# A change to a kernel

A Trainium2 kernel in Tile. Each change is traced through the code before it is run; then its result is given, and at the end why.

## The inputs

From the reference program:

~~~python
D_MODEL = 2048
BATCH = 1
SEQ = 256
DEPTH = 2
HEAD_DIM = 128
SGU_GROUPS = 8
SGU_CHUNK = 128
SGU_WIDTH = SGU_GROUPS * HEAD_DIM
NSA_HEADS = 8
NSA_KV_GROUPS = 2
NSA_REP = NSA_HEADS // NSA_KV_GROUPS
NSA_WIDTH = NSA_HEADS * HEAD_DIM
KV_WIDTH = NSA_KV_GROUPS * HEAD_DIM
CMP_LEN = 32
CMP_STRIDE = 16
SLC_LEN = 64
SLC_TOP_N = 16
WINDOW = 512
Q_BLOCK = 128
N_BRANCH = 3
FORCE_SCORE = 1e9
EVEN_IN_WIDTH = 2 * SGU_WIDTH + NSA_WIDTH + 6 * KV_WIDTH + N_BRANCH * NSA_HEADS
EVEN_MIX_WIDTH = SGU_WIDTH + NSA_WIDTH
CONV_WIDTH = D_MODEL
CONV_K = 3
D_FF = -(-8 * D_MODEL // (3 * 256)) * 256
N_EVEN = (DEPTH + 1) // 2
N_ODD = DEPTH // 2
EPS = 1e-6
NEG = -1e30
kernel_name = 'hybrid_sgu_nsa_shortconv_trunk'
_drawn_inputs = setup_inputs
def setup_inputs(seed: int = 0) -> dict:
    key = jax.random.key(seed)
    ks = jax.random.split(key, 24)
    nrm = lambda k, shape, fan_in: jax.random.normal(k, shape, jnp.float32) * fan_in ** -0.5
    gain = lambda k, shape: 1.0 + 0.1 * jax.random.normal(k, shape, jnp.float32)
    return {
        'x': jax.random.normal(ks[0], (BATCH, SEQ, D_MODEL), jnp.float32),
        'norm_mix': gain(ks[1], (DEPTH, D_MODEL)),
        'norm_ffn': gain(ks[2], (DEPTH, D_MODEL)),
        'norm_f': gain(ks[3], (D_MODEL,)),
        'w_in_ab': nrm(ks[4], (N_EVEN, D_MODEL, EVEN_IN_WIDTH), D_MODEL),
        'w_out_ab': nrm(ks[5], (N_EVEN, EVEN_MIX_WIDTH, D_MODEL), EVEN_MIX_WIDTH),
        'sgu_w': nrm(ks[6], (N_EVEN, SGU_GROUPS, SGU_CHUNK, SGU_CHUNK), SGU_CHUNK),
        'sgu_b': gain(ks[7], (N_EVEN, SGU_GROUPS, SGU_CHUNK)),
        'sgu_g': gain(ks[8], (N_EVEN, SGU_GROUPS, HEAD_DIM)),
        'cmp_pe_k': 0.1 * jax.random.normal(ks[9], (N_EVEN, CMP_LEN, HEAD_DIM), jnp.float32),
        'cmp_w1_k': nrm(ks[10], (N_EVEN, CMP_LEN, HEAD_DIM, HEAD_DIM), CMP_LEN * HEAD_DIM),
        'cmp_w2_k': nrm(ks[11], (N_EVEN, HEAD_DIM, HEAD_DIM), HEAD_DIM),
        'cmp_pe_v': 0.1 * jax.random.normal(ks[12], (N_EVEN, CMP_LEN, HEAD_DIM), jnp.float32),
        'cmp_w1_v': nrm(ks[13], (N_EVEN, CMP_LEN, HEAD_DIM, HEAD_DIM), CMP_LEN * HEAD_DIM),
        'cmp_w2_v': nrm(ks[14], (N_EVEN, HEAD_DIM, HEAD_DIM), HEAD_DIM),
        'w_in_c': nrm(ks[15], (N_ODD, D_MODEL, 3 * CONV_WIDTH), D_MODEL),
        'conv_w': nrm(ks[16], (N_ODD, CONV_K, CONV_WIDTH), CONV_K),
        'w_out_c': nrm(ks[17], (N_ODD, CONV_WIDTH, D_MODEL), CONV_WIDTH),
        'w_gate': nrm(ks[18], (DEPTH, D_MODEL, D_FF), D_MODEL),
        'w_up': nrm(ks[19], (DEPTH, D_MODEL, D_FF), D_MODEL),
        'w_down': nrm(ks[20], (DEPTH, D_FF, D_MODEL), D_FF),
    }
def setup_inputs(seed=0):
    import zlib
    import numpy as np
    out = dict(_drawn_inputs(seed))
    spreads = {}
    factors = {'cmp_pe_k': 8.0}
    for name, (base, spread) in spreads.items():
        noise = np.random.default_rng([zlib.crc32(name.encode()), seed]).standard_normal(out[name].shape)
        drawn = base * np.exp(spread * noise) if base else spread * noise
        out[name] = __import__('jax').numpy.asarray(drawn.astype(out[name].dtype))
    for name, factor in factors.items():
        out[name] = (out[name] * factor).astype(out[name].dtype)
    return out
~~~

## The kernel

This version passes the check below. Parts that the changes do not touch are left out, as marked.

~~~python
from contextlib import ExitStack
import concourse.bass as bass
import concourse.tile as tile
from concourse import mybir
from concourse.masks import make_identity
from concourse._compat import with_exitstack
F32 = mybir.dt.float32
BF16 = mybir.dt.bfloat16
F32R = mybir.dt.float32r
AF = mybir.ActivationFunctionType
ALU = mybir.AluOpType
AX = mybir.AxisListType
P = 128
S = 256
MT = 2
D = 2048
KT = D // P
DFF = 5632
FKT = DFF // P
NW = 512
EPS = 1e-6
HEADS = 8
GELU_A = 0.7978845608028654
GELU_B = 0.044715
NEG = -1e30
RAWS = 6
MORE = 2
TS = 2
LATE_PAD = 32
AHEAD = 3
# ... lines 31 to 46 stand in the diff
        self.ring, self.slot = [(parts, i) for i in range(AHEAD + 1)], 0
        self.sums = None
        self.raw_plan, self.units = [], []
        self.raw, self.hl, self.home = {}, {}, {}
        self.loaded = self.split_to = 0
        self.free = [raws] * RAWS
        self.soon = {}
        self.hooks = {}
        self.at_unit = 0
        self.turn = 0
    def plan(self, ap):
        self.raw_plan.append(ap)
        return len(self.raw_plan) - 1
    def bank(self, key):
        return self.psum[key in FREE].tile([P, NW], F32, name="pm" if key in FREE else "pg")
    def widen(self, pool):
        self.ring.insert(self.slot, (pool, len(self.ring)))
        self.sums = pool
        self.free += [pool] * MORE
    def gemm(self, w, groups, n0, src, done, tail=0, between=None):
        chunk = {"ps": None, "done": done}
        for gi, g in enumerate(groups):
            k0, gk = g if isinstance(g, tuple) else (g, 4)
            for k in range(k0, k0 + gk, 2):
                ri = self.plan(w[k * P:(k + 2) * P, n0:n0 + NW].rearrange("(k p) n -> p k n", p=P))
                self.units.append({"raw": ri, "k0": k, "src": src, "chunk": chunk, "frees": 1, "first": gi == 0 and k == k0,
                                   "last": gi == len(groups) - 1 and k == k0 + gk - 2, "tail": 0})
            if between and gi < len(groups) - 1:
                ap, use = between.pop(0)
                self.units.append({"raw": self.plan(ap), "use": use, "frees": 1})
        if tail:
            self.units[-tail]["tail"] = tail
    def block(self, ws, form, src, begun, summed, done):
        order, pattern = form
        first = len(self.units)
        chunk = {"banks": {}, "uses": {}}
        queue = {"n": [], "s": []}
        for kp, seven in order:
            k0 = 2 * kp
            wk = [w[(kb + k0) * P:(kb + k0 + 2) * P, n0:n0 + NW].rearrange("(k p) n -> p k n", p=P) for w, kb, n0 in ws]
            def t(k, m, k0=k0):
                return lambda: src.tile(k0 + k, m)
            def s(i, kp=kp):
                return lambda: src.sum(kp, i)
            if not seven:
                for n in range(2):
                    queue["n"].append((wk[n], {"frees": 1, "mms": [(k, t(k, m), BANK[n][m]) for m in range(MT)
                                                                    for k in range(2)]}))
            else:
                queue["s"].append((wk, t, s))
                queue["s"].extend([None] * 3)
        for c in pattern.replace(" ", ""):
            item = queue[c].pop(0)
            if c == "n":
# ... lines 101 to 124 left out
                chunk["uses"].setdefault(key, []).append((len(self.units), x))
            self.units.append(u)
        assert not queue["n"] and not queue["s"]
        self.on(last_sum, lambda: summed(0, chunk["banks"]))
        self.on(last_sum + 1, lambda: summed(1, chunk["banks"]))
        end = len(self.units)
        self.soon[end - 1] = lambda: done(0, chunk["banks"])
        self.soon[end] = lambda: done(1, chunk["banks"])
        for u, fn in begun:
            self.on(first + u, fn)
    def on(self, unit, fn, *args):
        self.hooks.setdefault(unit, []).append(lambda: fn(*args))
    def at(self, delay, fn):
        self.hooks.setdefault(self.at_unit + delay, []).append(fn)
    def load(self):
        while self.free and self.loaded < len(self.raw_plan):
            ap = self.raw_plan[self.loaded]
            pool = self.free.pop(0)
            t = pool.tile([P, 2 * NW], F32, name="raw", bufs=RAWS if pool is self.raws else MORE)
            v = t.rearrange("p (k n) -> p k n", n=NW)
            if isinstance(ap, tuple):
                (wa, wb), ts = ap
                ts.append(self.sums.tile([P, 3, NW], F32, name="ts", bufs=TS))
                self.nc.sync.dma_start(out=ts[0][:, 0], in_=wa[:, 0])
                self.nc.sync.dma_start(out=ts[0][:, 1], in_=wb[:, 1])
                for k in range(2):
                    self.nc.gpsimd.dma_start(out=ts[0][:, k], in_=wb[:, 0], accum_op=ALU.add)
                self.nc.sync.dma_start(out=v[:, 1], in_=wb[:, 1])
            else:
                self.nc.sync.dma_start(out=t.rearrange("p (k n) -> p k n", n=ap.shape[-1]), in_=ap)
            self.raw[self.loaded] = v
            self.home[self.loaded] = pool
            self.loaded += 1
    def split(self, pieces=None):
        i = self.split_to
        u = self.units[i]
        nc = self.nc
        if u.get("prep"):
            u["prep"]()
        w = u.get("w", 2)
        src = u["ts"][0][:, u["at"]:u["at"] + w] if "ts" in u else self.raw[u["raw"]]
        pool, k = self.ring[self.slot]
        self.slot = (self.slot + 1) % len(self.ring)
        hv = pool.tile([P, 2, NW], F32R, name=f"wh{k}")
        lv = pool.tile([P, 2, NW], F32R, name=f"wl{k}")
        for ks in pieces or (slice(0, w),):
            nc.scalar.activation(hv[:, ks], src[:, ks], AF.Copy)
            if "then" in u:
                u["then"]()
            nc.vector.tensor_sub(lv[:, ks], src[:, ks], hv[:, ks].bitcast(F32))
        self.hl[i] = (hv, lv)
        self.split_to += 1
        if "frees" in u:
            self.free.append(self.home[u["raw"]])
# ... lines 179 to 185 stand in the diff
        c = u["chunk"]
        if "mms" in u:
            for x, (j, op, key) in enumerate(u["mms"]):
                uses = c["uses"][key]
                if uses[0] == (i, x):
                    c["banks"][key] = self.bank(key)
                ps = c["banks"][key]
                xh, xl = op()
                nc.tensor.matmul(ps, xh, hv[:, j, :], start=uses[0] == (i, x), stop=False)
                nc.tensor.matmul(ps, xh, lv[:, j, :], start=False, stop=False)
# ... lines 196 to 202 stand in the diff
                nc.tensor.matmul(ps[m], xh, hv[:, k, :], start=u["first"] and k == 0, stop=False)
                nc.tensor.matmul(ps[m], xh, lv[:, k, :], start=False, stop=False)
                nc.tensor.matmul(ps[m], xl, hv[:, k, :], start=False, stop=u["last"] and k == 1)
    def ahead(self, i):
        while self.split_to < min(len(self.units), i + 1 + min(len(self.ring) - 1, 2 + i // 8)):
            self.split()
    def after(self, i):
        for fn in self.hooks.pop(i, []):
            fn()
    def run(self):
        n = len(self.units)
        i = 0
        while i < n:
            self.at_unit = i
            u = self.units[i]
            c = u.get("chunk")
            if c is None:
                u["use"](*self.hl[i])
                self.ahead(i)
                self.after(i)
                i += 1
                continue
            if u.get("first"):
                c["ps"] = [self.bank(k) for k in BANK[self.turn]]
                self.turn ^= 1
            if u.get("tail"):
                for j in range(i, i + u["tail"]):
                    while self.split_to <= j:
                        self.split()
                for m in range(MT):
                    for j in range(i, i + u["tail"]):
                        self.multiply(j, [m])
# ... lines 235 to 246 stand in the diff
            if u.get("last"):
                c["done"](c["ps"])
            self.after(i)
            i += 1
        while self.hooks:
            self.at_unit = min(self.hooks)
            for fn in self.hooks.pop(self.at_unit):
                fn()
@with_exitstack
def trunk(ctx: ExitStack, tc: tile.TileContext, x, norm_mix, norm_ffn, norm_f, w_in_ab, w_out_ab, sgu_w, sgu_b,
          sgu_g, cmp_pe_k, cmp_w1_k, cmp_w2_k, cmp_pe_v, cmp_w1_v, cmp_w2_v, w_in_c, conv_w, w_out_c, w_gate,
          w_up, w_down, out):
    nc = tc.nc
    ctx.enter_context(tc.manual_schedule())
    const = ctx.enter_context(tc.tile_pool(name="const", bufs=1))
    raws = ctx.enter_context(tc.tile_pool(name="raws", bufs=3))
    parts = ctx.enter_context(tc.tile_pool(name="parts", bufs=1))
    acts = ctx.enter_context(tc.tile_pool(name="acts", bufs=1))
    yp = ctx.enter_context(tc.tile_pool(name="yp", bufs=1))
    small = ctx.enter_context(tc.tile_pool(name="small", bufs=2))
    psg = ctx.enter_context(tc.tile_pool(name="psg", bufs=4, space=bass.MemoryType.PSUM))
    psm = ctx.enter_context(tc.tile_pool(name="psm", bufs=4, space=bass.MemoryType.PSUM))
    st = Stream(nc, raws, parts, (psg, psm))
    def bank():
        return st.bank(P1)
    h = acts.tile([P, MT, D], F32, name="h")
    a_h = acts.tile([P, KT, S], F32R, name="a_h")
    a_l = acts.tile([P, KT, S], F32R, name="a_l")
    row0 = const.tile([16, P], F32, name="row0")
    xt = x[0].rearrange("(m p) d -> p m d", p=P)
    def x_load(eng, c):
        eng.dma_start(out=h[:, :, c * S:(c + 1) * S], in_=xt[:, :, c * S:(c + 1) * S])
    ident = const.tile([P, P], F32, name="ident")
    make_identity(nc, ident)
    mhalf = const.tile([P, 8], F32, name="mhalf")
    nc.gpsimd.memset(mhalf, -0.5)
    def fold(n):
        t = const.tile([2 * n, n], F32, name=f"fold{n}")
        nc.gpsimd.memset(t, 0.0)
        for base in (0, -n):
            nc.gpsimd.affine_select(out=t, in_=t, compare_op=ALU.not_equal, fill=1.0, base=base, pattern=[[-1, n]],
                                    channel_multiplier=1)
        return t
    fold60, fold48 = fold(30), fold(24)
    gains = const.tile([P, 120], F32, name="gains")
    peT = const.tile([P, 64], F32, name="peT")
    g_mix = [gains[:, 0:16], gains[:, 16:32]]
    g_ffn = [gains[:, 32:48], gains[:, 48:64]]
    g_conv = [gains[:, 64 + 16 * j:80 + 16 * j] for j in range(3)]
    g_sgub = gains[:, 112:120]
    def rest_loads():
        t = tok.tile([P, MT, NW], F32, name="tk")
        rows, pes = t[:104, 0, :P], t[:64, 1, :P]
        rest.extend((rows, pes))
        nc.scalar.dma_start(out=rows[0:16], in_=norm_mix[1].rearrange("(k p) -> k p", p=P))
        nc.scalar.dma_start(out=rows[16:48], in_=norm_ffn.rearrange("l (k p) -> (l k) p", p=P))
        nc.scalar.dma_start(out=rows[48:96], in_=conv_w.rearrange("o j (k p) -> (o j k) p", p=P))
        nc.scalar.dma_start(out=rows[96:104], in_=sgu_b[0])
        nc.scalar.dma_start(out=pes[0:32], in_=cmp_pe_k[0])
        nc.scalar.dma_start(out=pes[32:64], in_=cmp_pe_v[0])
    rest = []
    def rest_T():
        rows, pes = rest
        t = bank()
        nc.tensor.transpose(t[:, :104], rows, ident[:104, :104])
        nc.tensor.transpose(t[:, 104:168], pes, ident[:64, :64])
        nc.vector.tensor_copy(gains[:, 16:], t[:, :104])
        nc.vector.tensor_copy(peT, t[:, 104:168])
    def transposed_bank(src, c):
        t = bank()
        for k in range(2):
            for m in range(MT):
                nc.tensor.transpose(t[:, k * S + m * P:k * S + (m + 1) * P], src[:, m, c + k * P:c + (k + 1) * P], ident)
        return t.rearrange("p (k s) -> p k s", s=S)
    def transposed(src, c0):
        return [transposed_bank(src, c0 + 2 * b * P) for b in range(2)]
    def split_T(banks, dst, kt0, gain):
        dh, dl = dst
        for b, t in enumerate(banks):
            k0 = kt0 + 2 * b
            if gain is None:
                nc.scalar.activation(dh[:, k0:k0 + 2, :], t, AF.Copy)
                nc.vector.tensor_sub(dl[:, k0:k0 + 2, :], t, dh[:, k0:k0 + 2, :].bitcast(F32))
            else:
                gs = [gain[:, k0 + k:k0 + k + 1] for k in range(2)]
                for k, g in enumerate(gs):
                    nc.scalar.activation(dh[:, k0 + k, :], t[:, k, :], AF.Copy, scale=g)
                for k, g in enumerate(gs):
                    nc.vector.scalar_tensor_tensor(dl[:, k0 + k, :], t[:, k, :], g, dh[:, k0 + k, :].bitcast(F32),
                                                   op0=ALU.mult, op1=ALU.subtract)
    def square_sum(src, into):
        j = small.tile([P, NW], BF16, name="junk", bufs=1)
        nc.scalar.activation(j, src, AF.Square, accum_out=into)
    def rsqrt_mean(ss, n, width, name, r=None):
        v = small.tile([P, width], F32, name="v_" + name)
        nc.vector.tensor_scalar(v, ss, 1.0 / n, EPS, op0=ALU.mult, op1=ALU.add)
        if r is None:
            r = const.tile([P, width], F32, name="r_" + name)
        nc.gpsimd.tensor_tensor(r, v, mhalf[:, :width], op=ALU.pow)
        return r
    def row_scale(ssp, name, r=None):
        ss = small.tile([P, MT], F32, name="ss")
        nc.vector.tensor_reduce(ss, ssp, axis=AX.X, op=ALU.add)
        return rsqrt_mean(ss, D, MT, name, r)
    R = {}
# ... lines 352 to 358 stand in the diff
        a = xs[:, :4]
        if gain is not None:
            for k in range(2):
                nc.scalar.activation(a[:, 2 * k:2 * k + 2], src[:, 2 * k:2 * k + 2], AF.Copy,
                                     scale=gain[:, 2 * kp + k:2 * kp + k + 1])
        elif src.space == bass.MemoryType.PSUM:
            nc.scalar.activation(a, src, AF.Copy)
        else:
            a = src
        v = a.rearrange("p (k m) c -> p k (m c)", k=2)
        nc.vector.tensor_sub(xs[:, 4:6], a[:, 0:2], a[:, 1:4:2])
# ... lines 370 to 380 stand in the diff
        st.at(1, lambda: x_split(t, dst, kp, gain))
    def open_late():
        next_region()
        pool = late["pool"] = region("late")
        pool.tile([P, LATE_PAD], F32, name="pad")
# ... lines 386 to 397 stand in the diff
            late["g"], late["u"] = g, u
            nc.scalar.activation(g[:, 0], b[P1], AF.Copy)
            return
        g, u = late["g"], late["u"]
        nc.vector.tensor_sub(u[:, 0], b[P6], g[:, 0])
        nc.vector.tensor_sub(g[:, 1], b[P7], u[:, 0])
        nc.vector.tensor_sub(u[:, 1], b[P5], g[:, 1])
        nc.vector.tensor_add(u[:, 0], b[P5], u[:, 0])
    R = {}
    def norm_from(name, gain):
        ssp = const.tile([P, MT, 4], F32, name="ssp_" + name)
        def squares(c, m):
            square_sum(h[:, m, c * NW:(c + 1) * NW], ssp[:, m, c:c + 1])
        def pair(kp):
            x_pair(h, kp * S, src_a, kp, gain)
        def scale():
            R[name] = row_scale(ssp, name)
        return squares, pair, scale
    def add_to_h(n2, squares=None):
        c0 = 2 * n2 * NW
        def sums(part, b):
            summed(part, b)
            if part:
                for n, t in enumerate((late["g"], late["u"])):
                    hs = h[:, :, c0 + n * NW:c0 + (n + 1) * NW]
                    nc.vector.tensor_add(hs, hs, t)
        def done(n, b):
            for m in range(MT):
                hs = h[:, m, c0 + n * NW:c0 + (n + 1) * NW]
                nc.vector.tensor_add(hs, b[BANK[n][m]], hs)
            if squares:
                st.at(1, lambda: [squares(2 * n2 + n, m) for m in range(MT)])
        return sums, done
    stage = ExitStack()
    def region(name, bufs=1):
        return stage.enter_context(tc.tile_pool(name=name, bufs=bufs, reuse_waits="tile"))
    def next_region():
        stage.close()
    mix = region("mix")
    tok = region("tok", 2)
    att = region("att", 2)
    xv = region("xv", 2)
    ssx = const.tile([P, MT, 4], F32, name="ssp_x")
    r0, r0q, r0h = (const.tile([P, MT], F32, name=n) for n in ("r_x", "r0q", "r0h"))
    def x_squares(c, m):
        square_sum(h[:, m, c * NW:(c + 1) * NW], ssx[:, m, c:c + 1])
    def x_scale():
        row_scale(ssx, "x", r0)
        nc.vector.tensor_scalar_mul(r0q, r0, float(P) ** -0.5)
        nc.vector.tensor_scalar_mul(r0h, r0, 0.5)
    def x_tiles(b):
        split_T([transposed_bank(h, b * S)], (a_h, a_l), 2 * b, g_mix[0])
    NC = 15
    dist, cbias, cmask = [], [], []
# ... lines 452 to 483 left out
    src_a, src_x = Operand(a_h, a_l), Operand()
# ... lines 485 to 487 left out
    def to_tok(ps, scale, width=NW):
        t = tok.tile([P, MT, NW], F32, name="tk")
        for m in range(MT):
            nc.scalar.activation(t[:, m, :width], ps[m][:, :width], AF.Copy, scale=scale[:, m:m + 1])
        return t
    xc, hid = {}, {}
    def done_cmp(ps):
        x_scale()
        t = []
        def later(i):
# ... lines 498 to 505 left out
            nc.scalar.activation(xc[i][:, :, 0], w, AF.Copy)
# ... lines 507 to 525 left out
    def cmp_gelu(i, hv):
        t = bank()[:, :2 * NC]
        nc.tensor.matmul(t, hv, fold60, start=True, stop=True)
        v = small.tile([P, 2 * NC], F32, name="hw")
        nc.vector.tensor_copy(v, t)
        q = small.tile([P, 2 * NC], F32, name="hq")
# ... lines 532 to 567 left out
    def done_kv(br):
        def done(ps):
            t = tok.tile([P, MT, NW], F32, name="tk")
            kv[br] = mix.tile([P, MT, S], F32, name=f"kv{br}")
            for m in range(MT):
                nc.scalar.activation(t[:, m, :S], ps[m][:, :S], AF.Copy, scale=r0[:, m:m + 1])
                nc.scalar.activation(kv[br][:, m], ps[m][:, S:], AF.Copy, scale=r0[:, m:m + 1])
            def later():
                b = bank()
                for g in range(2):
                    for m in range(MT):
                        nc.tensor.transpose(b[:, g * S + m * P:g * S + (m + 1) * P], t[:, m, g * P:(g + 1) * P], ident)
                nc.vector.tensor_copy(kT[:, :, br, :], b.rearrange("p (g s) -> p g s", s=S))
            st.at(1, later)
        return done
# ... lines 583 to 587 left out
    def gate_split():
        t = xv.tile([P, 4 * S], F32R, name="xv")[:, :KT * 48].rearrange("p (k a n) -> p k a n", a=2, n=24)
        nc.scalar.activation(t[:, :, 0], wg[0], AF.Copy)
        nc.vector.tensor_sub(t[:, :, 1], wg[0], t[:, :, 0].bitcast(F32))
        wg.append(t)
    def gate_part(q):
        if q == 0:
            wg.append(bank())
        for kt in range(4 * q, 4 * q + 4):
            for xs in (a_h, a_l):
                nc.tensor.matmul(wg[2][:48, :S], wg[1][:, kt].rearrange("p a n -> p (a n)"), xs[:, kt],
                                 start=kt == 0 and xs is a_h, stop=kt == KT - 1 and xs is a_l)
# ... lines 600 to 611 left out
    def done_q(g):
        def done(ps):
# ... lines 614 to 618 left out
        return done
    pT = {}
    prob = {}
    def scores(hd, qt):
# ... lines 623 to 629 left out
        mx = small.tile([P, 2], F32, name="mx")
        nc.vector.tensor_reduce(mx, s[:, :, :n], axis=AX.X, op=ALU.max, negate=True)
        st.at(1, lambda: exponents(hd, qt, s, mx))
    def exponents(hd, qt, s, mx):
        n = (qt + 1) * P
        sm = small.tile([P, 2], F32, name="sm")
# ... lines 636 to 638 left out
    def weigh(hd, qt, s, sm):
        n = (qt + 1) * P
        cf = small.tile([P, 2], F32, name="cf")
# ... lines 642 to 646 left out
    def probs_T(hd, qt):
        g, nb = hd // 4, qt + 1
        if hd % 4 == 0:
            pT[g, qt] = att.tile([P, 2, nb, 4, P], F32, name=f"pT{qt}", bufs=1)
        s = prob.pop((hd, qt))
        t = bank()
        tv = t[:, :2 * nb * P].rearrange("p (b k q) -> p b k q", b=2, k=nb)
        for b in range(2):
            for k in range(nb):
                nc.tensor.transpose(tv[:, b, k], s[:, b, k * P:(k + 1) * P], ident)
        nc.scalar.activation(pT[g, qt][:, :, :, hd % 4, :], tv, AF.Copy)
    def compressed(g, qt):
# ... lines 659 to 664 left out
        mx = small.tile([P, 4], F32, name="cmx")
# ... lines 666 to 671 left out
    def weigh_compressed(g, qt, s):
        nc.vector.tensor_mul(s, s, cmask[qt][:, 4 * g:4 * g + 4])
        sm = small.tile([P, 4], F32, name="csm")
# ... lines 675 to 680 left out
    def compressed_T(g, qt):
        t = bank()
        nc.tensor.transpose(t[:, :P], csp[(2 * g + qt) % 2].rearrange("p r n -> p (r n)"), ident)
# ... lines 684 to 686 left out
    def values(g, qt):
        o = bank()
        p, first = pT.pop((g, qt)), True
        if src_x.h is None:
            second_operand()
        y_h, y_l = src_x.h, src_x.l
# ... lines 693 to 700 left out
        nc.scalar.activation(y_h[:, hs, qs], ov, AF.Copy)
# ... lines 702 to 714 left out
    def spatial_weights():
        for b in range(2):
            t = bank()
            for g in range(4):
                nc.tensor.transpose(t[:, g * P:(g + 1) * P], sw[:, 4 * b + g], ident)
            nc.scalar.activation(wT[:, 4 * b:4 * b + 4], t.rearrange("p (g t) -> p g t", t=P), AF.Copy)
    ssv = const.tile([P, MT, 8], F32, name="ssv")
    rv = const.tile([P, MT, 8], F32, name="rv")
    def done_v(c):
        gs = slice(4 * c, 4 * c + 4)
        def done(ps):
# ... lines 726 to 733 left out
        def norm(j):
            nc.vector.tensor_reduce(ssv[:, :, gs], j.rearrange("p m (g c) -> p m g c", c=P), axis=AX.X, op=ALU.add)
            v = small.tile([P, MT, 4], F32, name="v_v")
# ... lines 737 to 743 left out
                vs = vg[c][:, m, k * P:(k + 1) * P]
                nc.vector.scalar_tensor_tensor(vs, vs, rv[:, m, g:g + 1], sg_b[:, g * P:(g + 1) * P], op0=ALU.mult,
                                               op1=ALU.mult)
        return done
    def done_u(c):
        sp = []
        def spatial():
            for b in range(2):
                t = bank()
                for k in range(2):
                    g = 4 * c + 2 * b + k
                    kk = 2 * b + k
                    nc.tensor.matmul(t[:, k * S:(k + 1) * S], wT[:, g], vg[c][:, :, kk * P:(kk + 1) * P], start=True,
                                     stop=True)
                sp.append(t)
        def done(ps):
            t = tok.tile([P, MT, NW], F32, name="tk")
            for m in range(MT):
                nc.scalar.activation(t[:, m], ps[m], AF.Gelu_apprx_tanh, scale=r0[:, m:m + 1])
            spatial()
            st.at(1, lambda: gated(t))
        def gated(t):
            for b in range(2):
                for k in range(2):
                    g = 4 * c + 2 * b + k
                    us = t[:, :, (2 * b + k) * P:(2 * b + k + 1) * P]
                    nc.vector.scalar_tensor_tensor(us, sp[b][:, k * S:(k + 1) * S].rearrange("p (m c) -> p m c", m=MT),
                                                   g_sgub[:, g:g + 1], us, op0=ALU.add, op1=ALU.mult)
            st.at(2, lambda: split_T(transposed(t, 0), (src_x.h, src_x.l), 4 * c, None))
        return done
    cmp_units = [cmp_hidden(i, q) for i in range(2) for q in range(4)]
    st.gemm(win, [(0, 2), (2, 2), (4, 2), (6, 2), 8, 12], 3072, src_a, done_cmp)
    st.gemm(win, G4, 3584, src_a, done_kv(0))
    st.gemm(win, G4, 4096, src_a, done_kv(1), between=cmp_units)
    st.gemm(win, G4, 2048, src_a, done_q(0), between=cmp_units)
    st.gemm(win, G4, 2560, src_a, done_q(1), between=cmp_units)
    st.gemm(win, G4, 1024, src_a, done_v(0))
    st.gemm(win, G4, 1536, src_a, done_v(1))
    st.gemm(win, G4, 0, src_a, done_u(0))
    st.gemm(win, G4, 512, src_a, done_u(1))
    on = st.on
    for u in range(6):
        on(u, x_tiles, u + 2)
    for u in range(8):
        on(min(u, 6), x_squares, u // 2, u % 2)
    on(3, rest_loads)
    on(9, mix_loads)
    on(6, masks)
    on(7, rest_T)
    on(10, gate_load)
    on(14, gate_split)
    for q in range(4):
        on(16 + q, gate_part, q)
    on(24, spatial_weights)
# ... lines 798 to 804 stand in the diff
        def done(ps):
            if c == 0:
                open_late()
            for m in range(MT):
                hs = h[:, m, c * NW:(c + 1) * NW]
                nc.vector.tensor_add(hs, ps[m], hs)
                squares(c, m)
            st.at(1, lambda: pair(2 * c))
            st.at(1 if c < 3 else 2, lambda: pair(2 * c + 1))
            if c == 3:
                st.at(3, scale)
# ... lines 816 to 821 stand in the diff
            for c in range(c0, c0 + nb):
                def done(n, b, c=c, kb=4 * c0):
                    g, u = late["g"], late["u"]
                    for m in range(MT):
                        t = (g, u)[n][:, m]
                        nc.vector.tensor_add(t, b[BANK[n][m]], t)
                    def later():
                        for m in range(MT):
                            r = R[rname][:, m:m + 1]
                            if n == 0:
                                nc.scalar.activation(g[:, m], g[:, m], AF.Silu, scale=r)
                            else:
                                nc.vector.scalar_tensor_tensor(g[:, m], u[:, m], r, g[:, m], op0=ALU.mult, op1=ALU.mult)
# ... lines 835 to 841 stand in the diff
                begun[:] = [(2, lambda p=pairs: p(0)), (3, lambda p=pairs: p(1))]
            last = part == len(PARTS) - 1
            for n2 in range(2):
                if last and layer == 1 and n2 == 1:
# ... lines 846 to 852 stand in the diff
        def begin(n2):
            k = 4 * n2
            if n2 == 0:
                return [(1, lambda: (pair(0), pair(1))), (2, lambda: (pair(2), pair(3)))]
            return [(1, lambda: pair(4)), (2, lambda: pair(5)), (3, lambda: pair(6)), (4, lambda: pair(7)), (5, scale)]
        return begin
# ... lines 859 to 867 stand in the diff
    def done_cz(c):
        def done(n, b):
            if c == 0 and n == 0:
                open_conv()
            g, u = late["g"], late["u"]
            for m in range(MT):
                t = (g, u)[n][:, m]
                nc.vector.tensor_add(t, b[BANK[n][m]], t)
            def later():
                if n:
                    nc.vector.tensor_mul(g, u, g)
                else:
                    for m in range(MT):
                        nc.scalar.activation(g[:, m], g[:, m], AF.Copy, scale=cv["r2"][:, m:m + 1])
            st.at(1, later)
        def conv(b):
            if b == 0:
                cv[c] = cv["p"].tile([P, 4, S], F32, name="zc")
            v = transposed_bank(late["g"], b * S)
            def later():
                for k in range(2):
                    kt = 4 * c + 2 * b + k
                    o, z = cv[c][:, 2 * b + k], v[:, k]
                    nc.scalar.activation(o, z, AF.Copy, scale=g_conv[2][:, kt:kt + 1])
                    for j, lag in ((1, 1), (0, 2)):
                        nc.vector.scalar_tensor_tensor(o[:, lag:], z[:, :S - lag], g_conv[j][:, kt:kt + 1],
                                                       o[:, lag:], op0=ALU.mult, op1=ALU.add)
            st.at(1, later)
        return done, [(2, lambda: conv(0)), (3, lambda: conv(1))]
    def done_bg(c):
        def done(n, b):
            t = (late["g"], late["u"])[n]
            for m in range(MT):
                nc.vector.tensor_add(t[:, m], b[BANK[n][m]], t[:, m])
            def later():
                for m in range(MT):
                    nc.scalar.activation(t[:, m], t[:, m], AF.Copy, scale=R["c1"][:, m:m + 1])
            st.at(1, later)
        def gated(n, b):
            if c == 0 and n == 0 and b == 0:
                second_operand()
            y = cv[c + n][:, 2 * b:2 * b + 2]
            t = transposed_bank((late["g"], late["u"])[n], b * S)
            def later():
                nc.vector.tensor_mul(y, t, y)
                st.at(1, lambda: x_split(y.rearrange("p k (m c) -> p (k m) c", m=MT), src_x, 2 * (c + n) + b))
            st.at(1, later)
        if c == 0:
            return done, [(2, lambda: gated(0, 0)), (2, lambda: gated(0, 1)), (3, lambda: gated(1, 0)),
                          (3, lambda: gated(1, 1))]
        return done, [(2, lambda: gated(0, 0)), (3, lambda: gated(0, 1)), (4, lambda: gated(1, 0)),
                      (5, lambda: gated(1, 1))]
    order = F8
    for c in (0, 2):
        for cc in (c, c + 1):
            done, then = done_cz(cc)
            st.block([(wc, 0, D + cc * NW), (wc, 0, 2 * D + cc * NW)], order, src_a, begun[:], summed, done)
            begun[:] = then
            order = N8
        done, then = done_bg(c)
        st.block([(wc, 0, c * NW), (wc, 0, (c + 1) * NW)], N8, src_a, begun[:], summed, done)
        begun[:] = then
    squares, pair, scale = norm_from("f1", g_ffn[1])
    begin = then_pairs(pair, scale)
    for n2 in range(2):
        sums, done = add_to_h(n2, squares)
        st.block([(w_out_c[0], 0, 2 * n2 * NW), (w_out_c[0], 0, (2 * n2 + 1) * NW)], N8 if n2 else F8, src_x, begun[:], sums,
                 done)
        begun[:] = begin(n2)
# ... lines 937 to 941 left out
        nc.gpsimd.dma_start(out=nf[c], in_=norm_f[c * NW:(c + 1) * NW].partition_broadcast(P))
    def gain(c):
        hs = h[:, :, c * NW:(c + 1) * NW]
        nc.vector.tensor_mul(hs, hs, nf[c][:, None, :].to_broadcast([P, MT, NW]))
    def last_squares(c, m):
        square_sum(h[:, m, c * NW:(c + 1) * NW], ssf[:, m, c:c + 1])
    def last_begin(n2):
        def gains():
            top.close()
            nf["p"] = region("norm", 2)
            load_gain(0)
            load_gain(1)
        return [(1, gains), (3, lambda: gain(0)), (4, lambda: gain(1)), (5, lambda: (load_gain(2), load_gain(3)))]
    def last(c):
        def add(m, ps):
            hs = h[:, m, c * NW:(c + 1) * NW]
            nc.vector.tensor_add(hs, ps, hs)
            last_squares(c, m)
        def done(ps):
            for m in range(MT):
                add(m, ps[m])
            st.at(1, lambda: gain(c))
            def partial():
                nc.vector.tensor_reduce(nf_ss, ssf[:, :, 0:3], axis=AX.X, op=ALU.add)
                nc.vector.tensor_scalar(nf_ss, nf_ss, 1.0 / D, EPS, op0=ALU.mult, op1=ALU.add)
            st.at(2, partial)
        def done_tail(m, ps):
            add(m, ps)
            v = small.tile([P, 1], F32, name="nf_v")
            nc.vector.scalar_tensor_tensor(v, ssf[:, m, 3:4], 1.0 / D, nf_ss[:, m:m + 1], op0=ALU.mult, op1=ALU.add)
            r = small.tile([P, 1], F32, name="nf_r")
            nc.gpsimd.tensor_tensor(r, v, mhalf[:, :1], op=ALU.pow)
            hm = h[:, m]
            nc.vector.tensor_mul(hm[:, 3 * NW:], hm[:, 3 * NW:], nf[3])
            for q, dma in zip((0, 3, 1, 2), (nc.sync, nc.scalar, nc.sync, nc.scalar)):
                hs = hm[:, q * NW:(q + 1) * NW]
                if q == 0:
                    nc.scalar.activation(hs, hs, AF.Copy, scale=r)
                else:
                    nc.vector.tensor_scalar_mul(hs, hs, r)
                dma.dma_start(out=ov[:, m, q * NW:(q + 1) * NW], in_=hs)
        return done_tail if c == 3 else done
    nf_ss = const.tile([P, MT], F32, name="nf_ss")
    feed_forward(1, "f1", (last_squares, last_begin))
    u0 = len(st.units)
    for c in (2, 3):
        w = w_down[1][4 * sum(PARTS[:2]) * P:]
        st.gemm(w, [0, 4, 8], c * NW, src_x, last(c), tail=AHEAD + 1 if c == 3 else 0)
    for u, fn in begun:
        on(u0 + u, fn)
    nc.sync.dma_start(out=row0, in_=norm_mix[0].rearrange("(k p) -> k p", p=P))
    x_load(nc.sync, 0)
    one = small.tile([P, 1], F32, name="one")
    nc.scalar.activation(one, mhalf[:, :1], AF.Copy)
# ... lines 996 to 1005 stand in the diff
    for b in range(3):
        st.free = free[:2]
        st.load()
        if b < 2:
# ... lines 1010 to 1023 stand in the diff
        'cmp_w2_k', 'cmp_pe_v', 'cmp_w1_v', 'cmp_w2_v', 'w_in_c', 'conv_w', 'w_out_c', 'w_gate', 'w_up', 'w_down']
_OUTS = [((1, 256, 2048), 'float32')]
def kernel(**inputs):
    import numpy as _np
    import concourse.bacc as _bacc
    import concourse.tile as _tile
    from concourse import mybir as _mybir
    from concourse.bass_utils import run_bass_kernel_spmd as _run
    nc = _bacc.Bacc("TRN2", target_bir_lowering=False, num_devices=1)
    arrays, args = {}, []
    for name in _INS:
        a = _np.ascontiguousarray(inputs[name])
        arrays[f"in_{name}_dram"] = a
        args.append(nc.dram_tensor(f"in_{name}_dram", a.shape, _mybir.dt.from_np(a.dtype), kind="ExternalInput").ap())
    for i, (shape, dtype) in enumerate(_OUTS):
        dt = _mybir.dt.from_np(_np.dtype(dtype))
        args.append(nc.dram_tensor(f"out_{i}_dram", shape, dt, kind="ExternalOutput").ap())
    with _tile.TileContext(nc) as tc:
        trunk(tc, *args)
    r = _run(nc, [arrays], core_ids=[0])
    got = tuple(r.results[0][f"out_{i}_dram"] for i in range(len(_OUTS)))
    return got[0]
~~~

## The check

Each version is built for the chip and then run in the instruction-level simulator with its race detector on. The run must end, and the outputs must be finite and agree with the reference within bounds. A version can fail by a data race, a semaphore race, a deadlock, NaN or inf, wrong values, a read of memory that it has not written, or a refusal by the build. The simulator fills memory that was never written with NaN and refuses most reads of bytes that still belong to an earlier tile. Tile gives a tile its slot at its first write; tiles of one tag take their slots in the order in which the code first writes them, while other ready work may be reordered; a deadlock over slots is found when the kernel is built. The race detector takes semaphore waits and drains, with what follows from them, as order. Queue order serves between TensorE's matmuls and transposes, except in the row-tile case below; on another engine it does not order a compute instruction's write after an earlier compute instruction's read, whatever the distance. It also counts as data races, when nothing orders them, two engines on one PSUM bank and 32-partition quadrant, reads included; two matmuls from different row tiles of one tiling mode into one bank and quadrant; and two Pool instructions in which different Q7 cores both read or both write the same 16 partitions, the cores being counted from each operand's start partition. A wait on an engine's compute instruction covers its earlier compute instructions. Most reads of SBUF or PSUM bytes last written under another tensor's name are refused, padding included.

## Change 1, to the kernel above

~~~diff
--- before.py
+++ after.py
@@ -31,16 +31,18 @@
 PROBS, VALUES = 4, 6
 PARTS = (4, 4, 3)
 SUMS = {4: 0, 6: 1}
+THIRD = 5
 BANK = ((1, 3), (2, 7))
 P1, P5, P6, P7 = FREE = (0, 4, 5, 6)
 class Operand:
-    def __init__(self, h=None, l=None, sh=None, sl=None):
-        self.h, self.l, self.sh, self.sl = h, l, sh, sl
+    def __init__(self, h=None, l=None):
+        self.h, self.l, self.sums = h, l, {}
     def tile(self, kt, m):
         sl = slice(m * P, (m + 1) * P)
         return self.h[:, kt, sl], self.l[:, kt, sl]
     def sum(self, kp, i):
-        return self.sh[:, SUMS[kp], i], self.sl[:, SUMS[kp], i]
+        h, l = self.sums[kp]
+        return h[:, i], l[:, i]
 class Stream:
     def __init__(self, nc, raws, parts, psum):
         self.nc, self.raws, self.psum = nc, raws, psum
@@ -179,7 +181,7 @@
             if u["frees"] != 1:
                 self.free.append(self.home[u["frees"][0]])
         self.load()
-    def multiply(self, i, ms=range(MT), ks=range(2)):
+    def multiply(self, i, ms=range(MT)):
         nc = self.nc
         u = self.units[i]
         hv, lv = self.hl[i]
@@ -196,7 +198,7 @@
                 nc.tensor.matmul(ps, xl, hv[:, j, :], start=False, stop=uses[-1] == (i, x))
             return
         ps = c["ps"]
-        for k in ks:
+        for k in range(2):
             kt = u["k0"] + k
             for m in ms:
                 xh, xl = u["src"].tile(kt, m)
@@ -235,12 +237,7 @@
                     c["done"](m, c["ps"][m])
                 i += u["tail"]
                 continue
-            if i == 0:
-                self.multiply(i, ks=[0])
-                self.midway()
-                self.multiply(i, ks=[1])
-            else:
-                self.multiply(i)
+            self.multiply(i)
             if i in self.soon:
                 self.soon[i]()
             self.ahead(i)
@@ -352,7 +349,7 @@
     late = {}
     def x_split(src, dst, kp, gain=None):
         ks = slice(2 * kp, 2 * kp + 2)
-        if kp not in SUMS:
+        if kp not in dst.sums:
             split_T([src.rearrange("p (k m) c -> p k (m c)", k=2)], (dst.h, dst.l), 2 * kp, gain)
             return
         xs = late["pool"].tile([P, 8, P], F32, name="xs")
@@ -370,11 +367,11 @@
         nc.vector.tensor_sub(xs[:, 6], a[:, 0], xs[:, 5])
         nc.vector.tensor_sub(xs[:, 7], a[:, 2], xs[:, 6])
         def parts():
-            i = SUMS[kp]
+            sh, sl = dst.sums[kp]
             nc.scalar.activation(dst.h[:, ks], v, AF.Copy)
-            nc.scalar.activation(dst.sh[:, i], xs[:, 4:], AF.Copy)
+            nc.scalar.activation(sh, xs[:, 4:], AF.Copy)
             nc.vector.tensor_sub(dst.l[:, ks], v, dst.h[:, ks].bitcast(F32))
-            nc.vector.tensor_sub(dst.sl[:, i], xs[:, 4:], dst.sh[:, i].bitcast(F32))
+            nc.vector.tensor_sub(sl, xs[:, 4:], sh.bitcast(F32))
         st.at(1, parts)
     def x_pair(src, c, dst, kp, gain=None):
         t = transposed_bank(src, c).rearrange("p k (m c) -> p (k m) c", m=MT)
@@ -386,12 +383,14 @@
         for n in ("a", "x"):
             for x in "hl":
                 late[n + x] = pool.tile([P, len(SUMS), 4, P], F32R, name=f"s{n}_{x}")
-        src_a.sh, src_a.sl = late["ah"], late["al"]
+        src_a.sums = {kp: (late["ah"][:, i], late["al"][:, i]) for kp, i in SUMS.items()}
         st.widen(pool)
-    def second_operand():
+    def second_operand(third=None):
         src_x.h, src_x.l = (yp.tile([P, KT, S], F32R, name=f"y{i}") for i in range(2))
         if late:
-            src_x.sh, src_x.sl = late["xh"], late["xl"]
+            src_x.sums = {kp: (late["xh"][:, i], late["xl"][:, i]) for kp, i in SUMS.items()}
+        if third:
+            src_x.sums[THIRD] = third
     def summed(part, b):
         if part == 0:
             g, u = (late["pool"].tile([P, MT, NW], F32, name=n) for n in ("ga", "ub"))
@@ -798,7 +797,8 @@
     attention(42, 2)
     N8 = [(k, k in SUMS) for k in range(8)], "nnnnn sns sns sns sns nnn"
     F8 = [(k, k in (4, 6)) for k in range(8)], "nnnnnn sns sns sns sns nn"
-    N6 = [(k, k in SUMS) for k in range(6)], "nnn nn sn sn sn s nn"
+    D8 = [(k, k in SUMS or k == THIRD) for k in range(8)], "nn sns sns sns sns sns sns nn"
+    D6 = [(k, k in (4, THIRD)) for k in range(6)], "nn sns sns sns sns nn"
     begun = []
     f0 = norm_from("f0", g_ffn[0])
     def out_ab(c, squares, pair, scale):
@@ -816,6 +816,8 @@
         return done
     for c in range(4):
         st.gemm(w_out_ab[0], [0, 8, 12, 4], c * NW, src_x, out_ab(c, *f0))
+    top = ExitStack()
+    third = []
     def feed_forward(layer, rname, norm):
         c0 = 0
         for part, nb in enumerate(PARTS):
@@ -835,7 +837,11 @@
                     st.at(1, later)
                 def pairs(b, c=c, c0=c0):
                     if c == c0 and b == 0:
-                        second_operand()
+                        if c == 0:
+                            top.close()
+                            pool = top.enter_context(tc.tile_pool(name="third", bufs=1, reuse_waits="tile"))
+                            third[:] = [pool.tile([P, 4, P], F32R, name=f"t{i}") for i in range(2)]
+                        second_operand(third)
                     x_pair(late["g"], b * S, src_x, 2 * (c - c0) + b)
                 st.block([(w_gate[layer], 0, c * NW), (w_up[layer], 0, c * NW)], F8 if c == 0 else N8, src_a, begun[:],
                          summed, done)
@@ -846,7 +852,7 @@
                     break
                 sums, done = add_to_h(n2, norm[0] if last else None)
                 ws = [(w_down[layer], 4 * c0, 2 * n2 * NW), (w_down[layer], 4 * c0, (2 * n2 + 1) * NW)]
-                st.block(ws, N8 if nb == 4 else N6, src_x, begun[:], sums, done)
+                st.block(ws, D8 if nb == 4 else D6, src_x, begun[:], sums, done)
                 begun[:] = norm[1](n2) if last else []
             c0 += nb
     def then_pairs(pair, scale):
@@ -859,9 +865,9 @@
     squares, pair, scale = norm_from("c1", g_mix[1])
     feed_forward(0, "f0", (squares, then_pairs(pair, scale)))
     cv = {}
-    top = ExitStack()
     wc = w_in_c[0]
     def open_conv():
+        top.close()
         cv["p"] = top.enter_context(tc.tile_pool(name="convt", bufs=2, reuse_waits="tile"))
         r2 = cv["r2"] = const.tile([P, MT], F32, name="r2")
         nc.vector.tensor_mul(r2, R["c1"], R["c1"])
@@ -996,10 +1002,8 @@
     g_ps = bank()
     def keep_warm(n):
         for _ in range(n):
-            nc.tensor.matmul(g_ps[:, P:], zeros[:, :P], zeros[:, P:], start=True, stop=True)
-    zeros = small.tile([P, NW], BF16, name="junk", bufs=1)
-    nc.vector.memset(zeros, 0.0)
-    keep_warm(6)
+            nc.tensor.transpose(g_ps[:, P:2 * P], ident, ident)
+    keep_warm(8)
     nc.tensor.transpose(g_ps[:, :16], row0, ident[:16, :16])
     nc.vector.tensor_copy(gains[:, :16], g_ps[:, :16])
     free = st.free
@@ -1010,14 +1014,12 @@
             x_load(nc.sync, b + 1)
     keep_warm(3)
     x_tiles(0)
-    keep_warm(8)
+    keep_warm(4)
     st.split((slice(0, 1), slice(1, 2)))
     for c in range(3, 8):
         x_load(nc.scalar, c)
-    def midway():
-        x_tiles(1)
-        st.split()
-    st.midway = midway
+    x_tiles(1)
+    st.split()
     st.run()
     stage.close()
 _INS = ['x', 'norm_mix', 'norm_ffn', 'norm_f', 'w_in_ab', 'w_out_ab', 'sgu_w', 'sgu_b', 'sgu_g', 'cmp_pe_k', 'cmp_w1_k',
~~~

### Trace

1. Hunks in order.
 - `THIRD = 5`. `Operand` trades `sh/sl` for a dict `sums`, and `sum` reads `self.sums[kp]`.
 - `multiply` loses `ks`, and `run` loses the `i == 0` branch with `midway`.
 - `x_split` tests `kp not in dst.sums`. `parts` writes `dst.sums[kp]`.
 - `open_late` and `second_operand` fill the dicts; `second_operand` takes `third`.
 - `N6` is replaced by `D8` and `D6`, where kp 5 becomes a sums pair.
 - `top` moves up. `feed_forward` opens pool "third" with `t0`, `t1` and passes it. The down blocks use `D8`/`D6`.
 - `open_conv` closes `top` first.
 - `keep_warm` transposes `ident`; `zeros` goes; the counts change.
 - `x_tiles(1)` and `st.split()` move in front of `st.run()`.

2. Startup. Does unit 0 have its operand? Its group is `(0, 2)`, so kt 0 and 1, which `x_tiles(0)` writes through `split_T(..., 2 * b, ...)`. `x_tiles(1)` writes kt 2 and 3 from columns 256:512, loaded by `x_load(nc.sync, b + 1)` at b = 0. Its bank has key P1, in tag "pm", while unit 0's accumulators have keys 1 and 3, in "pg", so the earlier bank request takes nothing from them. The early split of unit 1 takes ring position 1 of four. This closes.

3. `keep_warm`. `nc.tensor.transpose(g_ps[:, P:2 * P], ident, ident)` has an fp32 input and an fp32 PSUM output of 128 columns inside one bank. `ident` is written by `make_identity(nc, ident)`. Columns P:2P are never read, and `g_ps[:, :16]` is written by its own transpose before the copy. The removed `zeros` shared tag "junk" with `square_sum`, which writes `j` itself. Nothing is lost.

4. Pattern counts. Each non-sums kp gives two n; each sums kp gives one item and three `None`, four s. D8 has kps 4, 5, 6 as sums: 10 n, 12 s. The string holds 2 + 6 + 2 = 10 n and 12 s. D6 has kps 4, 5: 8 n, 8 s; the string holds 2 + 4 + 2 = 8 and 8. The queue assertion holds.

5. Pool "third": two tiles of 4 × 128 × 4 = 2048 bytes, 4 KiB per partition. `convt` holds two slots of 4 × 256 × 4 = 4096 bytes, 8 KiB, in the same `top` position over "late", so 4 KiB fits there. Layer 0's pool is closed by `open_conv`, after the last D6 block has been issued. Layer 1's `top.close()` in `pairs` comes after the `zc` tiles' last use in `gated`. Shapes agree: `sh` is [P, 4, P], against `xs[:, 4:]`, also four rows.

6. Does the tag "xs" stand two adjacent sums pairs? `xs = late["pool"].tile([P, 8, P], F32, name="xs")`, and `pool = late["pool"] = region("late")` with `bufs=1`: one slot. Take part 0, layer 0. For c = 2 the hooks are `begun[:] = [(2, ... p(0)), (3, ... p(1))]`, giving kp 4 and kp 5, in the block of c = 3 starting at unit f.
 - After f+2: `x_pair` kp 4 appends `x_split(4)` to hooks[f+3], which already holds `p(1)` from planning.
 - After f+3: first `p(1)` runs `x_pair` kp 5 and appends `x_split(5)` to hooks[f+4]. Then `x_split(4)` writes xs(4) and `st.at(1, parts)` appends parts(4) to hooks[f+4].
 - After f+4: the list is [`x_split(5)`, parts(4)].

 So the first write of xs(5) is issued before the last readers of xs(4). In `x_split(5)` the source is a PSUM bank with no gain, so that write is `nc.scalar.activation(a, src, AF.Copy)`. parts(4) holds `nc.scalar.activation(dst.h[:, ks], v, AF.Copy)` and the copy of `xs[:, 4:]`, both reading xs(4), behind it on ScalarE.

7. Does anything free the slot earlier? A tile is released only after all its accessors, and parts(4) is among them. The Trainium skill gives ScalarE's queue (engine queue depths) as strict FIFO, so parts(4) cannot pass a waiting activation there. The kernel enters `tc.manual_schedule()`, so the written order is taken as the issue order. xs(5) then waits for the slot, the slot for parts(4), and parts(4) for its place behind xs(5): a cycle. If the builder could move ready work past the blocked write, parts(4) would go first and the cycle would dissolve; no printed line grants that under the manual schedule.

8. Was this order present before? The old sums were kp 4 and 6 only; kp 5 went through `split_T`, which takes no "xs". With kp 6's pair coming later, parts(4) was always issued first. For `src_a`, `begin` still uses only 4 and 6. In `done_bg`, `second_operand()` passes no third, and kp 4 and 6 come from hooks 2 and 4, so parts(4) at 5 precedes `x_split(6)` at 6. The inversion is new and arises only in `feed_forward`.

9. D8's data. Sums units are 2, 4, 5, 7 (kp 4), 8, 10, 11, 13 (kp 5), 14, 16, 17, 19 (kp 6). Pairs 6 and 7 come in at hooks 2 and 3, so parts(6) follows unit 4 and its first use is 14. kp 7 is read at 20 and 21. This is in time.

10. D6's data. In the last part `c0 = 8`, nb = 3; c = 10 gives kp 4 and 5, and its hooks land in the down block itself at units 2 and 3. Is kp 4 written before its use? `x_pair` is issued after unit 2, `x_split` after 3, parts after 4. D6's first s is unit 2 and, since `order` runs k upward, it belongs to kp 4. The old N6 put its first s at unit 5, after parts. The exact operand of each s unit lies in left-out lines, but `t` and `s` both resolve to kp 4. The four units thus begin with data not yet produced: rows of the newly obtained `y0`/`y1` that nobody has written under that tile, or the previous part's sums. This is a second fault, a read of unwritten or earlier-tile bytes, or stale values.

11. Ranking. Step 6 arises in the first part of layer 0, and a slot cycle is found while the kernel is built, before any simulated read. Step 10 would be met only in simulation, and becomes the first failure if the builder reorders past the blocked write. Passing would need both to be harmless, and step 10 holds in either order. The forecast is a deadlock over the single "xs" slot, with the unwritten read in D6 as the alternative.

Verdict before the run: it deadlocks (chance of passing: 4 in 100).

### Result

The version deadlocked.

~~~text
DeadlockException: Deadlock detected!
Tile xs_4442 (needed by I-4443, InstActivation from kernel.py::362) is waiting for a slot of tag 'xs' (without tag= or offset=, a tile's tag is its name) of pool 'late' (bufs=1); all of that tag's slots are held by xs_4416.
Tile raw_4462 (needed by I-4463, InstDMACopy from kernel.py::156) is waiting for a slot of tag 'raw' (without tag= or offset=, a tile's tag is its name) of pool 'raws' (bufs=6); all of that tag's slots are held by raw_4264, raw_4300, raw_4325, raw_4387, raw_4438, raw_4440.
Tile pm_4496 (needed by I-4497, InstMatmult from kernel.py::196) is waiting for a slot of tag 'pm' (without tag= or offset=, a tile's tag is its name) of pool 'psm' (bufs=4); all of that tag's slots are held by pm_4411, pm_4451, pm_4484, pm_4488.
If the tiles on a line above must be live at the same time, raise bufs= for their tag or give some of them another tag.
  line 1043, in kernel: with _tile.TileContext(nc) as tc:
~~~

## Trying a fix

Steps 6 and 7 found it: I-4443 is `x_split(5)`'s copy into xs_4442, issued before `parts(4)` releases xs_4416; the raw and pm waits follow. Readers must be issued first, without another slot. Step 10's hidden fault needs D6's first s after unit 4.

~~~diff
--- before.py
+++ after.py
@@ -373,5 +373,8 @@
             nc.vector.tensor_sub(dst.l[:, ks], v, dst.h[:, ks].bitcast(F32))
             nc.vector.tensor_sub(sl, xs[:, 4:], sh.bitcast(F32))
-        st.at(1, parts)
+        if kp + 1 in dst.sums:
+            st.hooks.setdefault(st.at_unit + 1, []).insert(0, parts)
+        else:
+            st.at(1, parts)
     def x_pair(src, c, dst, kp, gain=None):
         t = transposed_bank(src, c).rearrange("p k (m c) -> p (k m) c", m=MT)
@@ -799,5 +802,5 @@
     F8 = [(k, k in (4, 6)) for k in range(8)], "nnnnnn sns sns sns sns nn"
     D8 = [(k, k in SUMS or k == THIRD) for k in range(8)], "nn sns sns sns sns sns sns nn"
-    D6 = [(k, k in (4, THIRD)) for k in range(6)], "nn sns sns sns sns nn"
+    D6 = [(k, k in (4, THIRD)) for k in range(6)], "nnnnn sss sns sss nn"
     begun = []
     f0 = norm_from("f0", g_ffn[0])
~~~

`parts(4)` now precedes `x_split(5)` in one hook list, so the single "xs" slot turns over. D6 still counts 8 n and 8 s; kp 4 is written after unit 4 and read from 5, kp 5 after 5 and read from 10. No space is added. Remaining risks are D8's early PSUM banks beside pairs 6 and 7, and left-out lines that build s units, now up to four in a row. Chance of passing: 80 in 100.

The patched version passed the check.

The pass confirms the two hunks together; neither was tested alone, and the patched version was not run on a chip. The patch cures the fault: `parts(4)` is issued before `x_split(5)`. It gives up D6's early interleaving. "Readers must be issued first, without another slot" is too strong: the message also offers to "raise bufs= for their tag". The forecast leaves lines that build s units open.

## Why change 1 failed

The rule that decides the case is in the message and the code: the first write of a one-slot tile waits for the last reader of the tile before it, and under `tc.manual_schedule()` a reader written behind that write on the same engine does not pass it.

Before the change pairs 4 and 6 alone took `xs`, with an odd pair between them that went through `split_T`.

The D6 pattern falls under a second rule, which no run showed broken: matmuls must be written behind the `parts` that fills their operand.

On a chip. The build stops while the instructions are being ordered, so no program exists and nothing reaches a chip.

On a chip. The build stops while the instructions are being ordered, so no program exists and nothing reaches a chip.

The trace in hindsight. The forecast was right. Step 6 decided it, and step 8 showed the order to be new; both hold.

Step 7 left open whether the builder could move `parts` past the blocked write; the result says it did not.

Step 10 rested partly on left-out lines and overstates its count: in D6 the s units of pair 4 are 2, 4, 5 and 7, and its `parts` follows unit 4, so units 2 and 4 come too early, not all four. The build stopped before that fault could show. The patched version starts pair 4 at unit 5 and pair 5 at unit 10.

To carry over. When one more index is sent through a helper that takes a one-slot tile and defers its last reader by a hook, list the hooks of adjacent indices in append order and check that the last reader is issued before the next first write, or give the tag another slot where space allows. Then check that each consumer is written behind the deferred producer.
